# Two-layer transformer trunk with attention, spatial gating and convolutional feed-forward

A Trainium2 kernel in Tile, and a series of changes to it. Each change is traced through the code, then its result is given.

The kernel runs two layers over 512 tokens of width 1024, with the residual held in eight `x_sb` tiles. Weights stream from HBM in the order of `PLAN`: each chunk is loaded into a `wraw` tile and split into a high and a low F32R half in a `wspl` tile, and `mm3` multiplies halves on TensorE with three accumulating matmuls. In each layer the `vv` and `a1` projections come first, then the token string `PROG_AT` interleaves the `u` and `a2` projections, attention scores, softmax, transposes, gating and output projections, and the feed-forward follows. Working tiles come from `k2p` (25 slots of 2 KiB), `k8p` (8 slots of 8 KiB) and `psp` (8 PSUM banks). The scheduler orders all engines by tracked reads and writes of tiles, and a slot returns to its pool after the last access of the tile in it.

## The inputs

The reference program's inputs, by name, type and shape:

~~~text
x: float32 [1, 512, 1024]
attn_norm_g: float32 [2, 1024]
w_in: float32 [2, 1024, 1792]
q_norm_g: float32 [2, 64]
k_norm_g: float32 [2, 64]
sg_norm_g: float32 [2, 8, 64]
sg_w: float32 [2, 8, 128, 128]
sg_b: float32 [2, 8, 128]
attn_out_g: float32 [2, 512]
sg_out_g: float32 [2, 512]
w_o: float32 [2, 1024, 1024]
ffn_norm_g: float32 [2, 1024]
w_up: float32 [2, 1024, 5632]
conv_w: float32 [2, 3, 5632]
conv_b: float32 [2, 5632]
w_down: float32 [2, 2816, 1024]
~~~

## The kernel

This version passes the check below.

~~~python
from contextlib import ExitStack
import numpy as np
import concourse.bass as bass
import concourse.tile as tile
from concourse import mybir
from concourse.masks import make_identity
from concourse._compat import with_exitstack
F32 = mybir.dt.float32
F32R = mybir.dt.float32r
I32 = mybir.dt.int32
AF = mybir.ActivationFunctionType
ALU = mybir.AluOpType
AX = mybir.AxisListType
P = 128
S = 512
D = 1024
KT = D // P
NT = S // P
DEPTH = 2
HD = 64
NH = 8
NKV = 2
DFF = 2816
NCT = DFF // P
EPS = 1e-6
GROUPS = [8, 8, 4, 2]
GCOLS = [256, 256, 512, 1024]
RAW_BUFS, SPL_BUFS, K8_BUFS, K2_BUFS = 4, 6, 8, 25
AHEAD_LOAD, AHEAD_SPLIT = 6, 3
PROG_AT = """
U00 U01 U02 U03 U10 U12 U13 U20 U11 K U21 Q0 U22 U23 Q1 U30 U31 U32 U33 G0
G1 G3 C00 C01 C02 C10 C11 C03 C12 G2 A0 C13 M0 M3 M1 M2 N0 N1 N3 N2
T00 T01 C20 T10 C23 C21 n A1 T13 L0 T02 T03 A2 C22 T11 T12 L1 L2 A3 B
C30 C32 C31 C33 L3 T20 O0 O1 T22 T23 T21 T30 D0 T31 R0 R1 R2 R3 O2 T32
Q2 T33 O3 S C40 D1 C41 C42 C43 C50 C51 C52 C53 S T40 T41 T42 T43 Q3 T50
T51 T52 T53 O4 C60 C61 C62 C63 C70 C72 O5 S C71 T60 C73 T61 T62 T63 S q0
q1 q2 T70 T71 T72 T73 O6 O7 P0 P1 q3 S S P2 P3 r S Z0 Z1 S
Z2 Z3 Z4 Z5 Z6 Z7
"""
PK_AN, PK_FN, PK_AO, PK_SO, PK_SB, PK_CW, PK_CB, PK_N = 0, 8, 16, 20, 24, 32, 32 + 3 * 2 * NCT, 32 + 4 * 2 * NCT
IN_W = {"vv": 512, "a1": 512, "u": 512, "a2": 256}
IN_K = {"vv": 2, "a1": 2, "u": 2, "a2": 4}
def ffn_order():
    order = []
    ng = len(GROUPS)
    for g in range(ng):
        lo = sum(GROUPS[:g])
        for j in range(lo, lo + GROUPS[g]):
            order.append(("up", j))
            if g > 0 and j == lo + 1 and g < ng - 1:
                order.append(("dn", g - 1))
    order.append(("dn", ng - 2))
    order.append(("dn", ng - 1))
    return order
def chunk_plan():
    plan = []
    for l in range(DEPTH):
        for nm in ("vv", "a1", "u", "a2"):
            plan += [((nm, l, i), IN_K[nm] * IN_W[nm]) for i in range(KT // IN_K[nm])]
            if nm == "a2":
                plan.append((("ws", l, 0), NH * P))
        for nm in ("so", "ao"):
            plan += [((nm, l, c, i), 1024) for c in range(2) for i in range(2)]
        for kind, i in ffn_order():
            if kind == "up":
                plan += [(("up", l, i, h), 1024) for h in range(2)]
            else:
                n, w = GROUPS[i], GCOLS[i]
                plan += [(("dn", l, i, q, h), n * w // 2) for q in range(D // w) for h in range(2)]
    return plan
PLAN = chunk_plan()
CH = 1024
class WStream:
    def __init__(self, nc, wdram, raw_pool, split_pool, ahead_load, ahead_split):
        self.nc, self.w = nc, wdram
        self.raw_pool, self.split_pool = raw_pool, split_pool
        self.al, self.as_ = ahead_load, ahead_split
        self.offs = []
        o = 0
        for _, n in PLAN:
            self.offs.append(o)
            o += n
        self.raw, self.spl = {}, {}
        self.loaded = self.split = self.pos = 0
    def chunk(self, i):
        o, n = self.offs[i] * P, PLAN[i][1]
        return self.w[o:o + n * P].rearrange("(p n) -> p n", p=P)
    def load_to(self, n):
        while self.loaded < min(n, len(PLAN)):
            i = self.loaded
            n_el = PLAN[i][1]
            t = self.raw_pool.tile([P, CH], F32, name="wraw")
            self.nc.sync.dma_start(out=t[:, 0:n_el], in_=self.chunk(i))
            self.raw[i] = t
            self.loaded += 1
    def split_to(self, n):
        nc = self.nc
        while self.split < min(n, len(PLAN)):
            i = self.split
            key, n_el = PLAN[i]
            raw = self.raw.pop(i)
            t = self.split_pool.tile([P, 2, CH], F32R, name="wspl")
            pieces = 2 if i == 0 or pool_lo(key) else 1
            st = n_el // pieces
            for a in range(0, n_el, st):
                e = slice(a, a + st)
                nc.scalar.activation(out=t[:, 0, e], in_=raw[:, e], func=AF.Copy)
                lo = nc.gpsimd if pool_lo(key) else nc.vector
                lo.tensor_tensor(out=t[:, 1, e], in0=raw[:, e], in1=t[:, 0, e].bitcast(F32), op=ALU.subtract)
            self.spl[i] = t
            self.split += 1
    def advance(self):
        self.load_to(self.pos + 1 + self.as_)
        self.split_to(self.pos + 1 + self.as_)
        self.load_to(self.pos + 1 + self.al)
    def next(self, key):
        i = self.pos
        assert PLAN[i][0] == key, (PLAN[i][0], key)
        self.advance()
        self.pos += 1
        return self.spl.pop(i)
def pool_lo(key):
    return key[0] in POOL_LO
ROPE_ENG = (0, 0)
WARM = 8
POOL_LO = ("u", "a2", "so", "ao")
@with_exitstack
def trunk_kernel(ctx: ExitStack, tc: tile.TileContext, xT, wts, pk, gq, rope, out):
    nc = tc.nc
    V, A, G, T = nc.vector, nc.scalar, nc.gpsimd, nc.tensor
    const = ctx.enter_context(tc.tile_pool(name="const", bufs=1))
    xp = ctx.enter_context(tc.tile_pool(name="xp", bufs=1))
    rawp = ctx.enter_context(tc.tile_pool(name="rawp", bufs=RAW_BUFS))
    splp = ctx.enter_context(tc.tile_pool(name="splp", bufs=SPL_BUFS))
    k8p = ctx.enter_context(tc.tile_pool(name="k8p", bufs=K8_BUFS))
    k2p = ctx.enter_context(tc.tile_pool(name="k2p", bufs=K2_BUFS))
    tiny = ctx.enter_context(tc.tile_pool(name="tiny", bufs=1))
    psp = ctx.enter_context(tc.tile_pool(name="psp", bufs=8, space=bass.MemoryType.PSUM))
    def k2(name="k2", dt=F32):
        return k2p.tile([P, 512], dt, tag="k2", name=name)
    def k8(name="k8", dt=F32):
        return k8p.tile([P, 4, 512], dt, tag="k8", name=name)
    def ps(name="ps"):
        return psp.tile([P, 512], F32, tag="ps", name=name)
    def tn(n, name, dt=F32):
        return tiny.tile([P, n], dt, tag=f"tiny_{name}_{n}", name=name)
    ones = const.tile([P, P], F32, name="ones")
    V.memset(ones, 1.0)
    ones_r = const.tile([P, P], F32R, name="ones_r")
    G.tensor_copy(out=ones_r, in_=ones)
    warm = const.tile([P, 1], F32, name="warm")
    V.memset(warm, 0.0)
    A.activation(out=warm, in_=warm, func=AF.Gelu_apprx_tanh)
    x_sb = [xp.tile([P, 512], F32, name=f"x{d}") for d in range(KT)]
    ws = WStream(nc, wts, rawp, splp, ahead_load=AHEAD_LOAD, ahead_split=AHEAD_SPLIT)
    pk0 = const.tile([P, KT], F32, name="pk0")
    nc.scalar.dma_start(out=pk0, in_=pk[:, 0, PK_AN:PK_AN + KT])
    n0 = PLAN[0][1]
    raw0 = rawp.tile([P, CH], F32, name="wraw")
    for i in range(2):
        nc.sync.dma_start(out=x_sb[i], in_=xT[:, i, :])
        nc.sync.dma_start(out=raw0[:, i * n0 // 2:(i + 1) * n0 // 2], in_=ws.chunk(0)[:, i * n0 // 2:(i + 1) * n0 // 2])
    ws.raw[0] = raw0
    ws.loaded = 1
    for i in range(1, 4):
        nc.sync.dma_start(out=x_sb[2 * i], in_=xT[:, 2 * i, :])
        nc.sync.dma_start(out=x_sb[2 * i + 1], in_=xT[:, 2 * i + 1, :])
        ws.load_to(i + 1)
    ident = const.tile([P, P], F32, name="ident")
    make_identity(nc, ident)
    wb = ps("warmup")
    for i in range(WARM):
        T.matmul(wb[:, 0:P], lhsT=ones, rhs=ones, start=True, stop=True)
    pk_sb = const.tile([P, DEPTH, PK_N], F32, name="pk_sb")
    nc.sync.dma_start(out=pk_sb, in_=pk)
    def rsqrt(v, y, n, name):
        t = tn(n, name + "t", I32)
        a = tn(n, name + "a")
        V.tensor_scalar(out=t, in0=v.bitcast(I32), scalar1=1, scalar2=None, op0=ALU.logical_shift_right)
        V.tensor_scalar(out=y.bitcast(I32), in0=t, scalar1=-1, scalar2=0x5F3759DF, op0=ALU.mult, op1=ALU.add)
        for _ in range(3):
            V.tensor_tensor(out=a, in0=y, in1=y, op=ALU.mult)
            V.scalar_tensor_tensor(out=a, in0=a, scalar=-0.5, in1=v, op0=ALU.mult, op1=ALU.mult)
            V.scalar_tensor_tensor(out=y, in0=a, scalar=1.5, in1=y, op0=ALU.add, op1=ALU.mult)
    def sq_accumulate(acc, src, first):
        if first:
            A.activation(out=acc, in_=src, func=AF.Square)
        else:
            sq = k2("sq")
            A.activation(out=sq, in_=src, func=AF.Square)
            G.tensor_tensor(out=acc, in0=acc, in1=sq, op=ALU.add)
    def row_rsqrt(acc, width, name):
        bank = ps()
        for b in range(NT):
            T.matmul(bank[:, b:b + 1], lhsT=acc[:, b * P:(b + 1) * P], rhs=ones[:, 0:1], start=(b == 0), stop=(b == NT - 1))
        v = tn(NT, name + "v")
        V.tensor_scalar(out=v, in0=bank[:, 0:NT], scalar1=1.0 / width, scalar2=EPS, op0=ALU.mult, op1=ALU.add)
        r = tn(NT, name + "r")
        rsqrt(v, r, NT, name)
        return r
    def row_broadcast(r):
        rh, rl = tn(NT, "rh", F32R), tn(NT, "rl")
        V.tensor_copy(out=rh, in_=r)
        V.tensor_tensor(out=rl, in0=r, in1=rh.bitcast(F32), op=ALU.subtract)
        bank = ps()
        for i, part in enumerate((rh.bitcast(F32), rl)):
            diag = k2("diag", F32R).rearrange("p (b j) -> p b j", b=NT)
            V.tensor_tensor(out=diag, in0=ident.unsqueeze(1).to_broadcast([P, NT, P]),
                            in1=part.unsqueeze(2).to_broadcast([P, NT, P]), op=ALU.mult)
            T.matmul(bank, lhsT=ones_r, rhs=diag, start=(i == 0), stop=(i == 1))
        rb = k2("rb")
        A.activation(out=rb, in_=bank, func=AF.Copy)
        return rb
    def split_x(d, gcol):
        hi, lo = k2("xh", F32R), k2("xl", F32R)
        A.activation(out=hi, in_=x_sb[d], func=AF.Copy, scale=gcol)
        V.scalar_tensor_tensor(out=lo, in0=x_sb[d], scalar=gcol, in1=hi.bitcast(F32), op0=ALU.mult, op1=ALU.subtract)
        return hi, lo
    def mm3(out, lh, ll, rh, rl, start, stop):
        T.matmul(out, lhsT=lh, rhs=rh, start=start, stop=False)
        T.matmul(out, lhsT=lh, rhs=rl, start=False, stop=False)
        T.matmul(out, lhsT=ll, rhs=rh, start=False, stop=stop)
    xs = [None] * KT
    sqacc = None
    for l in range(DEPTH):
        def col(o):
            return pk_sb[:, l, o:o + 1]
        if l == 0:
            sqacc = k2("sqacc")
            for d in range(KT):
                if d % 2 == 0 and d > 0:
                    ws.split_to(d // 2 + 1)
                xs[d] = split_x(d, pk0[:, d:d + 1])
                if d == 0:
                    ws.split_to(1)
                if d > 0:
                    sq_accumulate(sqacc, x_sb[d - 1], d == 1)
            sq_accumulate(sqacc, x_sb[KT - 1], False)
        gq_sb = const.tile([P, P], F32, name="gq_sb")
        tc.keep_in_program_order(nc.sync.dma_start(out=gq_sb, in_=gq[l, 0:P].partition_broadcast(P)))
        sgn_bc = k2("sgn")
        tc.keep_in_program_order(nc.sync.dma_start(out=sgn_bc, in_=gq[l, P:640].partition_broadcast(P)))
        rope_sb = k2("rope").rearrange("p (t b d) -> p t b d", t=2, b=NT)
        tc.keep_in_program_order(nc.sync.dma_start(out=rope_sb, in_=rope))
        tab = const.tile([P, 4, NT, HD], F32, name="tab")
        for i, (g0, c) in enumerate(((0, 1.0), (64, -0.125))):
            gsl = gq_sb[:, g0:g0 + HD]
            if c != 1.0:
                G.tensor_scalar(out=gsl, in0=gsl, scalar1=c, scalar2=1.0, op0=ALU.mult, op1=ALU.mult)
            G.tensor_tensor(out=tab[:, 2 * i], in0=rope_sb[:, 0], in1=gsl.unsqueeze(1).to_broadcast([P, NT, HD]), op=ALU.mult)
            for hf in range(2):
                for sw in range(2):
                    o, s_ = hf * 32 + sw * 16, hf * 32 + (1 - sw) * 16
                    G.tensor_tensor(out=tab[:, 2 * i + 1, :, o:o + 16], in0=rope_sb[:, 1, :, o:o + 16],
                                    in1=gsl[:, s_:s_ + 16].unsqueeze(1).to_broadcast([P, NT, 16]), op=ALU.mult)
        def in_group(nm, korder, hooks=None):
            width = IN_W[nm]
            banks = [ps(f"{nm}_{b}") for b in range(NT)]
            for c in range(4):
                w = ws.next((nm, l, c))
                wv = w[:, :, 0:2 * width].rearrange("p t (k n) -> p t k n", k=2)
                if korder:
                    seq = [(k, b) for k in range(2) for b in range(NT)]
                else:
                    seq = [(k, b) for b in range(NT) for k in range(2)]
                if korder and c == 0:
                    hi, lo = xs[0]
                    for lt, rt, first in ((hi, 0, True), (lo, 0, False), (hi, 1, False)):
                        for b in range(NT):
                            T.matmul(banks[b][:, 0:width], lhsT=lt[:, b * P:(b + 1) * P], rhs=wv[:, rt, 0], start=first, stop=False)
                    seq = seq[NT:]
                for k, b in seq:
                    kt = c * 2 + k
                    hi, lo = xs[kt]
                    sl = slice(b * P, (b + 1) * P)
                    mm3(banks[b][:, 0:width], hi[:, sl], lo[:, sl], wv[:, 0, k], wv[:, 1, k], kt == 0, kt == KT - 1)
                if hooks and c in hooks:
                    hooks[c]()
            return banks
        def qk_stat(ssq, bank, b, nh):
            sq = k2("sq")
            A.activation(out=sq[:, 0:nh * HD], in_=bank[:, 0:nh * HD], func=AF.Square)
            V.reduce_sum(out=ssq[:, b * nh:(b + 1) * nh], in_=sq[:, 0:nh * HD].rearrange("p (h d) -> p h d", h=nh), axis=AX.X)
        def qk_norm(ssq, banks, nh, name):
            s3 = ssq.rearrange("p (b h) -> p b h", b=NT)
            V.tensor_tensor(out=s3, in0=s3, in1=r2.unsqueeze(2).to_broadcast([P, NT, nh]), op=ALU.mult)
            V.tensor_scalar(out=ssq, in0=ssq, scalar1=1.0 / HD, scalar2=EPS, op0=ALU.mult, op1=ALU.add)
            f = tn(NT * nh, name + "f")
            rsqrt(ssq, f, NT * nh, name)
            f3 = f.rearrange("p (b h) -> p b h", b=NT)
            V.tensor_tensor(out=f3, in0=f3, in1=r.unsqueeze(2).to_broadcast([P, NT, nh]), op=ALU.mult)
            qn = k8("qn")
            for b in range(NT):
                V.tensor_tensor(out=qn[:, b, 0:nh * HD].rearrange("p (h d) -> p h d", h=nh),
                                in0=banks[b][:, 0:nh * HD].rearrange("p (h d) -> p h d", h=nh),
                                in1=f[:, b * nh:(b + 1) * nh].unsqueeze(2).to_broadcast([P, nh, HD]), op=ALU.mult)
            return qn
        def rope_pair(eng, qn, h0, ti):
            src = qn[:, :, h0 * HD:(h0 + 2) * HD].rearrange("p b (h d) -> p b h d", h=2)
            rot, tmp = k2("rot"), k2("rtmp")
            r4 = rot.rearrange("p (b h d) -> p b h d", b=NT, h=2)
            t4 = tmp.rearrange("p (b h d) -> p b h d", b=NT, h=2)
            eng.tensor_tensor(out=r4, in0=src, in1=tab[:, 2 * ti].unsqueeze(2).to_broadcast([P, NT, 2, HD]), op=ALU.mult)
            for hf in range(2):
                for sw in range(2):
                    o, s_ = hf * 32 + sw * 16, hf * 32 + (1 - sw) * 16
                    eng.tensor_tensor(out=t4[:, :, :, o:o + 16], in0=src[:, :, :, s_:s_ + 16],
                                      in1=tab[:, 2 * ti + 1, :, o:o + 16].unsqueeze(2).to_broadcast([P, NT, 2, 16]), op=ALU.mult)
            eng.tensor_tensor(out=rot, in0=rot, in1=tmp, op=ALU.add)
            return rot
        def transpose4(rot):
            bank = ps("tr")
            for b in range(NT):
                T.transpose(bank[:, b * P:(b + 1) * P], rot[:, b * P:(b + 1) * P], ident)
            return bank
        lohalf, hihalf = slice(0, 64), slice(64, 128)
        qt = [None, None]
        qs = [None] * NH
        def q_stacks(pi, bank):
            for par in range(2):
                h = 2 * pi + par
                if h % 4 == 0:
                    qt[h // 4] = k8("qs", F32R)
                a, o = (lohalf, hihalf) if par == 0 else (hihalf, lohalf)
                st = qt[h // 4][:, h % 4]
                A.activation(out=st[a], in_=bank[a], func=AF.Copy)
                V.tensor_tensor(out=st[o], in0=bank[a], in1=st[a].bitcast(F32), op=ALU.subtract)
                qs[h] = st
        def k_stacks(bank):
            kt_ = k8("kk", F32R)
            res = []
            for par in range(2):
                a, o = (lohalf, hihalf) if par == 0 else (hihalf, lohalf)
                kh, kl = kt_[:, 2 * par], kt_[:, 2 * par + 1]
                for d_ in (a, o):
                    A.activation(out=kh[d_], in_=bank[a], func=AF.Copy)
                    V.tensor_tensor(out=kl[d_], in0=bank[a], in1=kh[a].bitcast(F32), op=ALU.subtract)
                res.append((kh, kl))
            return res
        vvx, kk, rots = {}, [], {}
        def vv_stat():
            vvg = vvx["g"]
            ss = tn(NT * NH, "ssv")
            for b in range(NT):
                sq = k2("sq")
                A.activation(out=sq, in_=vvg[:, b], func=AF.Square)
                V.reduce_sum(out=ss[:, b * NH:(b + 1) * NH], in_=sq.rearrange("p (h d) -> p h d", h=NH), axis=AX.X)
            V.tensor_scalar(out=ss, in0=ss, scalar1=1.0 / HD, scalar2=EPS, op0=ALU.mult, op1=ALU.add)
            vvx["r"] = tn(NT * NH, "rsv")
            rsqrt(ss, vvx["r"], NT * NH, "sv")
            vvx["h"], vvx["l"] = k8("vh", F32R), k8("vl", F32R)
        def vv_norm(b):
            vvg, rs, vh, vl = vvx["g"], vvx["r"], vvx["h"], vvx["l"]
            V.tensor_tensor(out=vvg[:, b].rearrange("p (h d) -> p h d", h=NH), in0=vvg[:, b].rearrange("p (h d) -> p h d", h=NH),
                            in1=rs[:, b * NH:(b + 1) * NH].unsqueeze(2).to_broadcast([P, NH, HD]), op=ALU.mult)
            G.tensor_tensor(out=vvg[:, b], in0=vvg[:, b], in1=sgn_bc, op=ALU.mult)
            A.activation(out=vh[:, b], in_=vvg[:, b], func=AF.Copy)
            V.tensor_tensor(out=vl[:, b], in0=vvg[:, b], in1=vh[:, b].bitcast(F32), op=ALU.subtract)
        vb = in_group("vv", True)
        r = row_rsqrt(sqacc, D, "rx")
        r2 = tn(NT, "r2")
        V.tensor_tensor(out=r2, in0=r, in1=r, op=ALU.mult)
        vvx["g"] = k8("vvg")
        for b in range(NT):
            A.activation(out=vvx["g"][:, b], in_=vb[b], func=AF.Gelu_apprx_tanh, scale=r[:, b:b + 1])
        vv_stat()
        for b in range(NT):
            vv_norm(b)
        ab = in_group("a1", False)
        ssq1 = tn(NT * 6, "qass")
        for b in range(NT):
            qk_stat(ssq1, ab[b], b, 6)
        qn1 = qk_norm(ssq1, ab, 6, "qa")
        vs = const.tile([P, NKV, NT, P], F32R, name="vs")
        for b in range(NT):
            vsrc = ab[b][:, 384:512].rearrange("p (h d) -> p h d", h=NKV)
            A.activation(out=vs[:, :, b, 0:HD], in_=vsrc, func=AF.Copy, scale=r[:, b:b + 1])
            V.scalar_tensor_tensor(out=vs[:, :, b, HD:P], in0=vsrc, scalar=r[:, b:b + 1], in1=vs[:, :, b, 0:HD].bitcast(F32),
                                   op0=ALU.mult, op1=ALU.subtract)
        krot = rope_pair(V, qn1, 0, 1)
        rots[0] = rope_pair(G, qn1, 2, 0)
        rots[1] = rope_pair(V, qn1, 4, 0)
        wa2 = []
        ssq2 = tn(NT * 4, "qbss")
        cb = []
        def a2_unit(b):
            if b == 0:
                wa2.extend(ws.next(("a2", l, c)).rearrange("p t (k n) -> p t k n", k=4) for c in range(2))
            cb.append(ps("a2"))
            for kt in range(KT):
                hi, lo = xs[kt]
                sl = slice(b * P, (b + 1) * P)
                w = wa2[kt // 4]
                mm3(cb[b][:, 0:256], hi[:, sl], lo[:, sl], w[:, 0, kt % 4], w[:, 1, kt % 4], kt == 0, kt == KT - 1)
        def a2_chain():
            rots["qn"] = qk_norm(ssq2, cb, 4, "qb")
        def a2_rope(i):
            rots[2 + i] = rope_pair(V if ROPE_ENG[i] else G, rots["qn"], 2 * i, 0)
        def scores(h, b):
            kh, kl = kk[h // 4]
            if b == 0:
                pts[h] = ({}, tiny.tile([P, NT], F32, tag="m4", name="m4", bufs=3), tiny.tile([P, NT], F32, tag="sm", name="sm", bufs=3))
            pt, m4, sm = pts[h]
            bank = ps("sc")
            lt = qs[h][:, b * P:(b + 1) * P]
            T.matmul(bank, lhsT=lt, rhs=kh, start=True, stop=False)
            T.matmul(bank, lhsT=lt, rhs=kl, start=False, stop=True)
            V.tensor_reduce(out=m4[:, b:b + 1], in_=bank, axis=AX.X, op=ALU.min)
            p = k2("p")
            A.activation(out=p, in_=bank, func=AF.Exp, scale=-1.0, bias=m4[:, b:b + 1], accum_out=sm[:, b:b + 1])
            V.reciprocal(out=sm[:, b:b + 1], in_=sm[:, b:b + 1])
            G.tensor_scalar(out=p, in0=p, scalar1=sm[:, b:b + 1], scalar2=1.0, op0=ALU.mult, op1=ALU.mult)
            pt[b] = p
        ats = []
        att = [None]
        asq = [None]
        pair = []
        pts, pT = {}, {}
        def tr_p(h, s):
            if s == 0:
                pT[h] = (k8("ph", F32R), k8("pl", F32R))
            ph, pl = pT[h]
            pt = pts[h][0]
            bank = ps("pT")
            for b in range(NT):
                T.transpose(bank[:, b * P:(b + 1) * P], pt[b][:, s * P:(s + 1) * P], ident)
            A.activation(out=ph[:, s], in_=bank, func=AF.Copy)
            V.tensor_tensor(out=pl[:, s], in0=bank, in1=ph[:, s].bitcast(F32), op=ALU.subtract)
        def pv(h):
            ph, pl = pT.pop(h)
            bank = ps("pv")
            for s in range(NT):
                T.matmul(bank, lhsT=vs[:, h // 4, s], rhs=ph[:, s], start=(s == 0), stop=False)
            for s in range(NT):
                T.matmul(bank, lhsT=vs[:, h // 4, s], rhs=pl[:, s], start=False, stop=(s == NT - 1))
            if h % 2 == 0:
                pair.append(k2("att"))
            at = pair[-1]
            a, o = (lohalf, hihalf) if h % 2 == 0 else (hihalf, lohalf)
            A.activation(out=at[a], in_=bank[o], func=AF.Copy)
            V.tensor_tensor(out=at[a], in0=at[a], in1=bank[a], op=ALU.add)
        def pair_split(pi):
            at = pair[pi]
            if pi % 2 == 0:
                att[0] = k8("ats", F32R)
            hi, lo = att[0][:, 2 * (pi % 2)], att[0][:, 2 * (pi % 2) + 1]
            A.activation(out=hi, in_=at, func=AF.Copy, scale=col(PK_AO + pi))
            V.scalar_tensor_tensor(out=lo, in0=at, scalar=col(PK_AO + pi), in1=hi.bitcast(F32), op0=ALU.mult, op1=ALU.subtract)
            ats.append((hi, lo))
        def pair_square(pi):
            at = pair[pi]
            if pi == 0:
                asq[0] = k2("asq")
                A.activation(out=asq[0], in_=at, func=AF.Square)
            else:
                sq = k2("sq")
                A.activation(out=sq, in_=at, func=AF.Square)
                V.tensor_tensor(out=asq[0], in0=asq[0], in1=sq, op=ALU.add)
        sgx = {}
        def mix(hp):
            if hp == 0:
                sgx["w"] = ws.next(("ws", l, 0)).rearrange("p t (h q) -> p t h q", h=NH)
            w, sgo, vh, vl = sgx["w"], vvx["u"], vvx["h"], vvx["l"]
            bank = ps("mix")
            for j in range(2):
                h = 2 * hp + j
                hs = slice(h * HD, (h + 1) * HD)
                mm3(bank[:, j * 256:(j + 1) * 256], w[:, 0, h], w[:, 1, h], vh[:, :, hs], vl[:, :, hs], True, True)
            for j in range(2):
                h = 2 * hp + j
                hs = slice(h * HD, (h + 1) * HD)
                V.scalar_tensor_tensor(out=sgo[:, :, hs], in0=bank[:, j * 256:(j + 1) * 256].rearrange("p (c d) -> p c d", c=NT),
                                       scalar=col(PK_SB + h), in1=sgo[:, :, hs], op0=ALU.add, op1=ALU.mult)
        sss = tn(NT, "sss")
        def sg_square(b):
            sq = k2("sq")
            A.activation(out=sq, in_=vvx["u"][:, b], func=AF.Square, accum_out=sss[:, b:b + 1])
        def sg_norm():
            V.tensor_scalar(out=sss, in0=sss, scalar1=1.0 / 512, scalar2=EPS, op0=ALU.mult, op1=ALU.add)
            sgx["r"] = tn(NT, "rsg")
            rsqrt(sss, sgx["r"], NT, "sg")
        def sg_scale(b):
            sgo = vvx["u"]
            V.tensor_scalar(out=sgo[:, b], in0=sgo[:, b], scalar1=sgx["r"][:, b:b + 1], scalar2=None, op0=ALU.mult)
        sgs = []
        def sg_tr(f):
            bank = ps("sgt")
            for b in range(NT):
                T.transpose(bank[:, b * P:(b + 1) * P], vvx["u"][:, b, f * P:(f + 1) * P], ident)
            hi, lo = k2("sgh", F32R), k2("sgl", F32R)
            A.activation(out=hi, in_=bank, func=AF.Copy, scale=col(PK_SO + f))
            V.scalar_tensor_tensor(out=lo, in0=bank, scalar=col(PK_SO + f), in1=hi.bitcast(F32), op0=ALU.mult, op1=ALU.subtract)
            sgs.append((hi, lo))
        wo = {}
        def out_mm(kind, dt, src):
            c = dt // 4
            if (kind, c) not in wo:
                wo[kind, c] = [ws.next((kind, l, c, i)).rearrange("p t (k n) -> p t k n", k=2) for i in range(2)]
            bank = ps(kind)
            cs = slice((dt % 4) * P, (dt % 4 + 1) * P)
            for f in range(4):
                wv = wo[kind, c][f // 2]
                mm3(bank, wv[:, 0, f % 2, cs], wv[:, 1, f % 2, cs], src[f][0], src[f][1], f == 0, f == 3)
            return bank
        nsg = [0]
        def sg_out():
            dt = nsg[0]
            nsg[0] += 1
            bank = out_mm("so", dt, sgs)
            V.tensor_tensor(out=x_sb[dt], in0=x_sb[dt], in1=bank, op=ALU.add)
        ub, wu = {}, []
        def u_unit(c, b):
            if b == 0:
                wu.append(ws.next(("u", l, c)).rearrange("p t (k n) -> p t k n", k=2))
            if c == 0:
                ub[b] = ps("u")
            for k in range(2):
                kt = 2 * c + k
                hi, lo = xs[kt]
                sl = slice(b * P, (b + 1) * P)
                mm3(ub[b], hi[:, sl], lo[:, sl], wu[c][:, 0, k], wu[c][:, 1, k], kt == 0, kt == KT - 1)
        def u_evac(b):
            if b == 0:
                vvx["u"] = k8("u")
            A.activation(out=vvx["u"][:, b], in_=ub[b], func=AF.Gelu_apprx_tanh, scale=r[:, b:b + 1])
        newxs = [None] * KT
        def ao_out(dt):
            nonlocal sqacc
            bank = out_mm("ao", dt, ats)
            if dt == 0:
                sgx["rb"] = row_broadcast(sgx["ra"])
                sqacc = k2("sqacc")
            tm = k2("aot")
            V.tensor_tensor(out=tm, in0=bank, in1=sgx["rb"], op=ALU.mult)
            V.tensor_tensor(out=x_sb[dt], in0=x_sb[dt], in1=tm, op=ALU.add)
            newxs[dt] = split_x(dt, col(PK_FN + dt))
            sq_accumulate(sqacc, x_sb[dt], dt == 0)
        steps = {
            "U": u_unit, "G": u_evac, "Z": ao_out,
            "K": lambda: kk.extend(k_stacks(transpose4(krot))),
            "Q": lambda n: q_stacks(n, transpose4(rots[n])),
            "C": scores, "T": tr_p, "O": pv,
            "A": lambda n: (a2_unit(n), qk_stat(ssq2, cb[n], n, 4)),
            "B": a2_chain, "D": a2_rope,
            "M": mix, "N": sg_square, "n": sg_norm, "L": sg_scale, "R": sg_tr, "S": sg_out,
            "P": pair_split, "q": pair_square,
            "r": lambda: sgx.update(ra=row_rsqrt(asq[0], 512, "ra")),
            "b": lambda: sgx.update(rb=row_broadcast(sgx["ra"])),
        }
        def run(prog):
            for tok in prog.split():
                steps[tok[0]](*(int(c) for c in tok[1:]))
        run(PROG_AT)
        xs = newxs
        rb, rf, held = [None], [None], [None]
        gt = {}
        gpair = [None]
        def up(j):
            banks = [ps("upg"), ps("upv")]
            wv = [ws.next(("up", l, j, hf)).rearrange("p t (k n) -> p t k n", k=4) for hf in range(2)]
            seq = [(k, i) for k in range(KT) for i in range(2)] if j == 0 else [(k, i) for i in range(2) for k in range(KT)]
            for n, (k, i) in enumerate(seq):
                cs = slice(i * P, (i + 1) * P)
                mm3(banks[i], wv[k // 4][:, 0, k % 4, cs], wv[k // 4][:, 1, k % 4, cs], xs[k][0], xs[k][1], k == 0, k == KT - 1)
                if j == 1 and n == KT - 1:
                    rb[0] = row_broadcast(rf[0])
                    up_post(0, held[0])
            if j == 0:
                rf[0] = row_rsqrt(sqacc, D, "rf")
                held[0] = banks
            else:
                up_post(j, banks)
        def up_post(j, banks):
            t = []
            ht = k8("ht")
            for i in range(2):
                ct = i * NCT + j
                h = ht[:, i]
                V.tensor_tensor(out=h, in0=banks[i], in1=rb[0], op=ALU.mult)
                tt = ht[:, 2 + i]
                A.activation(out=tt, in_=h, func=AF.Identity, scale=col(PK_CW + 2 * NCT + ct), bias=col(PK_CB + ct))
                V.scalar_tensor_tensor(out=tt[:, 1:S], in0=h[:, 0:S - 1], scalar=col(PK_CW + ct), in1=tt[:, 1:S],
                                       op0=ALU.mult, op1=ALU.add)
                V.scalar_tensor_tensor(out=tt[:, 0:S - 1], in0=h[:, 1:S], scalar=col(PK_CW + 4 * NCT + ct), in1=tt[:, 0:S - 1],
                                       op0=ALU.mult, op1=ALU.add)
                t.append(tt)
            A.activation(out=t[0], in_=t[0], func=AF.Silu)
            V.tensor_tensor(out=t[0], in0=t[0], in1=t[1], op=ALU.mult)
            if j % 2 == 0:
                gpair[0] = k8("g", F32R)
            hi, lo = gpair[0][:, 2 * (j % 2)], gpair[0][:, 2 * (j % 2) + 1]
            A.activation(out=hi, in_=t[0], func=AF.Copy)
            V.tensor_tensor(out=lo, in0=t[0], in1=hi.bitcast(F32), op=ALU.subtract)
            gt[j] = (hi, lo)
        def down(g):
            nonlocal sqacc, xs
            n, w = GROUPS[g], GCOLS[g]
            c0 = sum(GROUPS[:g])
            last = g == len(GROUPS) - 1
            nxt = [None] * KT
            for q in range(D // w):
                wv = [ws.next(("dn", l, g, q, hf))[:, :, 0:n * w // 2].rearrange("p t (k n) -> p t k n", k=n // 2) for hf in range(2)]
                for i in range(w // P):
                    dt = q * (w // P) + i
                    cs = slice(i * P, (i + 1) * P)
                    bank = ps("dn")
                    for c in range(n):
                        hi, lo = gt[c0 + c]
                        wc = wv[c // (n // 2)]
                        ci = c % (n // 2)
                        mm3(bank, wc[:, 0, ci, cs], wc[:, 1, ci, cs], hi, lo, c == 0, c == n - 1)
                    if last and l == DEPTH - 1 and dt == KT - 1:
                        for hs, eng in ((slice(0, 256), nc.sync), (slice(256, 512), nc.scalar)):
                            V.tensor_tensor(out=x_sb[dt][:, hs], in0=x_sb[dt][:, hs], in1=bank[:, hs], op=ALU.add)
                            eng.dma_start(out=out[:, dt, hs], in_=x_sb[dt][:, hs])
                        continue
                    V.tensor_tensor(out=x_sb[dt], in0=x_sb[dt], in1=bank, op=ALU.add)
                    if last:
                        if l == DEPTH - 1:
                            nc.sync.dma_start(out=out[:, dt, :], in_=x_sb[dt])
                        else:
                            gc = pk_sb[:, l + 1, PK_AN + dt:PK_AN + dt + 1]
                            nxt[dt] = split_x(dt, gc)
                            if dt == 0:
                                sqacc = k2("sqacc")
                            sq_accumulate(sqacc, x_sb[dt], dt == 0)
            if last and l < DEPTH - 1:
                xs = nxt
        for kind, i in ffn_order():
            if kind == "up":
                up(i)
            else:
                down(i)
def host_arrays(x, attn_norm_g, w_in, q_norm_g, k_norm_g, sg_norm_g, sg_w, sg_b,
                attn_out_g, sg_out_g, w_o, ffn_norm_g, w_up, conv_w, conv_b, w_down):
    f32 = np.float32
    (x, attn_norm_g, w_in, q_norm_g, k_norm_g, sg_norm_g, sg_w, sg_b, attn_out_g, sg_out_g, w_o, ffn_norm_g, w_up,
     conv_w, conv_b, w_down) = [np.asarray(a) for a in (
         x, attn_norm_g, w_in, q_norm_g, k_norm_g, sg_norm_g, sg_w, sg_b, attn_out_g, sg_out_g, w_o, ffn_norm_g, w_up,
         conv_w, conv_b, w_down)]
    xT = np.ascontiguousarray(x[0].T.reshape(KT, P, S).transpose(1, 0, 2))
    def blk(w):
        k, n = w.shape
        return w.reshape(k // P, P, n).transpose(1, 0, 2).reshape(P, -1)
    cols = {}
    for l in range(DEPTH):
        w = w_in[l]
        cols["a1", l] = np.concatenate([w[:, 512:640], w[:, 0:256], w[:, 640:768]], axis=1)
        cols["a2", l] = w[:, 256:512]
        cols["vv", l] = w[:, 1280:1792]
        cols["u", l] = w[:, 768:1280]
    wsT = sg_w.transpose(0, 3, 1, 2).reshape(DEPTH, P, NH * P)
    parts = []
    for key, n_el in PLAN:
        kind, l = key[0], key[1]
        if kind in IN_W:
            a = blk(cols[kind, l][key[2] * IN_K[kind] * P:(key[2] + 1) * IN_K[kind] * P])
        elif kind == "ws":
            a = wsT[l]
        elif kind in ("so", "ao"):
            r0 = (512 if kind == "so" else 0) + key[3] * 256
            a = blk(w_o[l][r0:r0 + 256, key[2] * 512:(key[2] + 1) * 512])
        elif kind == "up":
            j, hf = key[2], key[3]
            rows = w_up[l][hf * 512:(hf + 1) * 512]
            a = blk(np.concatenate([rows[:, j * P:(j + 1) * P], rows[:, DFF + j * P:DFF + (j + 1) * P]], axis=1))
        else:
            g, q, hf = key[2], key[3], key[4]
            n, w = GROUPS[g], GCOLS[g]
            r0 = (sum(GROUPS[:g]) + hf * (n // 2)) * P
            a = blk(w_down[l][r0:r0 + n // 2 * P, q * w:(q + 1) * w])
        assert a.shape == (P, n_el)
        parts.append(a.reshape(-1))
    wts = np.concatenate(parts)
    def cols_of(v):
        return v.reshape(-1, P).T
    pk = np.stack([np.concatenate(
        [cols_of(attn_norm_g[l]), cols_of(ffn_norm_g[l]), cols_of(attn_out_g[l]), cols_of(sg_out_g[l]), sg_b[l].T]
        + [cols_of(conv_w[l][t]) for t in range(3)] + [cols_of(conv_b[l])], axis=1) for l in range(DEPTH)], axis=1)
    gq = np.concatenate([q_norm_g, k_norm_g, sg_norm_g.reshape(DEPTH, -1)], axis=1)
    t = np.arange(S)
    inv = (f32(1.0) / np.power(f32(10000.0), np.arange(0, 32, 2, dtype=f32) / f32(32))).astype(f32)
    ang = [((t // 64).astype(f32)[:, None] * inv).astype(f32), ((t % 64).astype(f32)[:, None] * inv).astype(f32)]
    c = np.concatenate([np.cos(ang[0]), np.cos(ang[0]), np.cos(ang[1]), np.cos(ang[1])], axis=1)
    s = np.concatenate([-np.sin(ang[0]), np.sin(ang[0]), -np.sin(ang[1]), np.sin(ang[1])], axis=1)
    rope = np.stack([a.astype(f32).reshape(NT, P, HD).transpose(1, 0, 2) for a in (c, s)], axis=1)
    return {k: np.ascontiguousarray(v) for k, v in
            dict(xT=xT, wts=wts, pk=pk, gq=gq, rope=rope).items()}
_INS = ["xT", "wts", "pk", "gq", "rope"]
def build(arrays):
    import concourse.bacc as _bacc
    nc = _bacc.Bacc("TRN2", target_bir_lowering=False, num_devices=1)
    args = [nc.dram_tensor(f"in_{n}", arrays[n].shape, mybir.dt.from_np(arrays[n].dtype), kind="ExternalInput").ap()
            for n in _INS]
    args.append(nc.dram_tensor("out_y", (P, KT, S), F32, kind="ExternalOutput").ap())
    with tile.TileContext(nc) as tc:
        trunk_kernel(tc, *args)
    return nc
def kernel(**inputs):
    from concourse.bass_utils import run_bass_kernel_spmd as _run
    arrays = host_arrays(**inputs)
    nc = build(arrays)
    r = _run(nc, [{f"in_{n}": arrays[n] for n in _INS}], core_ids=[0])
    y = r.results[0]["out_y"]
    return np.ascontiguousarray(y.transpose(2, 1, 0).reshape(1, S, D))
~~~

## The check

Each version is built for the chip and then run in the instruction-level simulator with its race detector on. The run must end, and the outputs must be finite and agree with the reference within bounds. A version can fail by a data race (a PSUM bank conflict among them), a semaphore race, a deadlock, NaN or inf, wrong values, a read of memory that it has not written, or a refusal by the build. The simulator fills memory that was never written with NaN and refuses most reads of bytes that still belong to an earlier tile. Tile gives a tile its slot at its first write; tiles of one tag take their slots in the order in which the code first writes them, while other ready work may be reordered; a deadlock over slots is found when the kernel is built.

## Change 1, to the kernel above

~~~diff
--- before.py
+++ after.py
@@ -55,7 +55,7 @@
 def chunk_plan():
     plan = []
     for l in range(DEPTH):
-        for nm in ("vv", "a1", "u", "a2"):
+        for nm in ("a1", "vv", "u", "a2"):
             plan += [((nm, l, i), IN_K[nm] * IN_W[nm]) for i in range(KT // IN_K[nm])]
             if nm == "a2":
                 plan.append((("ws", l, 0), NH * P))
@@ -356,17 +356,10 @@
             G.tensor_tensor(out=vvg[:, b], in0=vvg[:, b], in1=sgn_bc, op=ALU.mult)
             A.activation(out=vh[:, b], in_=vvg[:, b], func=AF.Copy)
             V.tensor_tensor(out=vl[:, b], in0=vvg[:, b], in1=vh[:, b].bitcast(F32), op=ALU.subtract)
-        vb = in_group("vv", True)
+        ab = in_group("a1", True)
         r = row_rsqrt(sqacc, D, "rx")
         r2 = tn(NT, "r2")
         V.tensor_tensor(out=r2, in0=r, in1=r, op=ALU.mult)
-        vvx["g"] = k8("vvg")
-        for b in range(NT):
-            A.activation(out=vvx["g"][:, b], in_=vb[b], func=AF.Gelu_apprx_tanh, scale=r[:, b:b + 1])
-        vv_stat()
-        for b in range(NT):
-            vv_norm(b)
-        ab = in_group("a1", False)
         ssq1 = tn(NT * 6, "qass")
         for b in range(NT):
             qk_stat(ssq1, ab[b], b, 6)
@@ -380,6 +373,13 @@
         krot = rope_pair(V, qn1, 0, 1)
         rots[0] = rope_pair(G, qn1, 2, 0)
         rots[1] = rope_pair(V, qn1, 4, 0)
+        vb = in_group("vv", False)
+        vvx["g"] = k8("vvg")
+        for b in range(NT):
+            A.activation(out=vvx["g"][:, b], in_=vb[b], func=AF.Gelu_apprx_tanh, scale=r[:, b:b + 1])
+        vv_stat()
+        for b in range(NT):
+            vv_norm(b)
         wa2 = []
         ssq2 = tn(NT * 4, "qbss")
         cb = []
~~~

This change moves the `a1` projection, its q/k norms and its rope ahead of the `vv` projection, in both `chunk_plan` and the layer body. Two things are to be checked: whether the `k2` slots suffice while `xs`, `sgn_bc`, `krot` and `rots` are all held through the `vv` work, and whether the `ab` banks have their last reads ahead of the point where `psp` must supply the `vb` banks.

`xs` holds sixteen `k2` tiles, `sgn_bc` is one more, and the three `rope_pair` calls write three `rot` and three `rtmp` tiles: 16 + 1 + 6 = 23. `sqacc` has its last read in `row_rsqrt`, and `rope_sb` is only read to build `tab`, so both are gone by the end of `krot`. `vv_stat` needs one `sq` slot, which makes 24 of 25. `vv_norm` then finishes with `sgn_bc`, and `K`, `Q0` and `Q1` transpose the three rotated tiles, so `C00` meets the sixteen `xs` tiles alone.

`psp` has eight banks. `ab` takes four, and the one of `row_rsqrt` is drained by its `V.tensor_scalar`, so four are left for `vb` even with all of `ab` held. The reads of `ab`, in `qk_stat`, `qk_norm` and the two writes of `vs`, stand ahead of `in_group("vv", False)` and use `r`, `r2` and `a1` results only. None waits for `vb`, so the banks of the `U` steps follow.

`chunk_plan` lists `a1` first, as `ws.next` asserts, and both groups have width 512 and two k blocks per chunk.

Verdict: it passes the check.

Result: the version passed the check.

## Change 2, to the kernel above

~~~diff
--- before.py
+++ after.py
@@ -25,7 +25,7 @@
 EPS = 1e-6
 GROUPS = [8, 8, 4, 2]
 GCOLS = [256, 256, 512, 1024]
-RAW_BUFS, SPL_BUFS, K8_BUFS, K2_BUFS = 4, 6, 8, 25
+RAW_BUFS, SPL_BUFS, K8_BUFS, K2_BUFS = 5, 6, 8, 24
 AHEAD_LOAD, AHEAD_SPLIT = 6, 3
 PROG_AT = """
 U00 U01 U02 U03 U10 U12 U13 U20 U11 K U21 Q0 U22 U23 Q1 U30 U31 U32 U33 G0
@@ -100,12 +100,16 @@
             key, n_el = PLAN[i]
             raw = self.raw.pop(i)
             t = self.split_pool.tile([P, 2, CH], F32R, name="wspl")
-            pieces = 2 if i == 0 or pool_lo(key) else 1
+            pieces = 2 if i == 0 else 1
             st = n_el // pieces
             for a in range(0, n_el, st):
                 e = slice(a, a + st)
                 nc.scalar.activation(out=t[:, 0, e], in_=raw[:, e], func=AF.Copy)
-                lo = nc.gpsimd if pool_lo(key) else nc.vector
+                if key[0] in DMA_LO:
+                    nc.scalar.activation(out=t[:, 1, e], in_=raw[:, e], func=AF.Copy, scale=-1.0)
+                    nc.gpsimd.dma_start(out=t[:, 1, e].bitcast(F32), in_=raw[:, e], accum_op=ALU.add)
+                    continue
+                lo = nc.gpsimd if key[0] in POOL_LO else nc.vector
                 lo.tensor_tensor(out=t[:, 1, e], in0=raw[:, e], in1=t[:, 0, e].bitcast(F32), op=ALU.subtract)
             self.spl[i] = t
             self.split += 1
@@ -119,11 +123,10 @@
         self.advance()
         self.pos += 1
         return self.spl.pop(i)
-def pool_lo(key):
-    return key[0] in POOL_LO
 ROPE_ENG = (0, 0)
 WARM = 8
-POOL_LO = ("u", "a2", "so", "ao")
+POOL_LO = ()
+DMA_LO = ("a1", "u", "a2", "ws", "so", "ao", "up", "dn")
 @with_exitstack
 def trunk_kernel(ctx: ExitStack, tc: tile.TileContext, xT, wts, pk, gq, rope, out):
     nc = tc.nc
~~~

This change forms the low half of most weight chunks by a negated copy and an accumulating DMA, raises `RAW_BUFS` to 5 and lowers `K2_BUFS` to 24. Two things are to be checked: whether the accumulating DMA into `t[:, 1, e]` is ordered after the negated copy and before the matmuls, and whether all pools together fit the usable bytes of an SBUF partition.

ScalarE writes `t[:, 1, e]` with `scale=-1.0`, and `nc.gpsimd.dma_start` with `accum_op=ALU.add` then reads and rewrites the same slice. `mm3` reads it as the low operand. All three name one `wspl` tile, so the scheduler tracks both edges and places a wait on each. The order holds.

Bytes per partition follow from the tile shapes. `const` holds four tiles of 512 B, `pk_sb` of 1664 B, `tab` and `vs` of 4096 B each, and two tiles padded to 32 B: 11.69 KiB. `xp` takes 8 × 2 = 16, `rawp` 5 × 4 = 20, `splp` 6 × 8 = 48, `k8p` 8 × 8 = 64 and `k2p` 24 × 2 = 48 KiB. The sum is 207.69 KiB.

The Trainium skill, page "SBUF — State Buffer", gives about 208 KiB usable of the 224. `tiny` opens next and needs 25 × 32 + 4 × 128 + 4 × 96 + 4 × 64 = 1952 B, or 1.91 KiB, where about 0.3 is left. One `k2` slot fewer returns 2 KiB, while the fifth `wraw` slot costs 4. `tiny` cannot be placed.

Verdict: the build refuses it.

Result: the version was refused by the build.

~~~text
ValueError: Not enough space for pool "tiny" with 1.90625 kb per partition, max_allocated=0 in MemoryType.SB. There was 0.15625 kb per partition left
  Pool allocated at kernel.py:140
  line 705, in kernel: nc = build(arrays)
  line 700, in build: trunk_kernel(tc, *args)
~~~

## Change 3, to the kernel above

~~~diff
--- before.py
+++ after.py
@@ -25,7 +25,7 @@
 EPS = 1e-6
 GROUPS = [8, 8, 4, 2]
 GCOLS = [256, 256, 512, 1024]
-RAW_BUFS, SPL_BUFS, K8_BUFS, K2_BUFS = 4, 6, 8, 25
+RAW_BUFS, SPL_BUFS, K8_BUFS, K2_BUFS = 5, 6, 8, 23
 AHEAD_LOAD, AHEAD_SPLIT = 6, 3
 PROG_AT = """
 U00 U01 U02 U03 U10 U12 U13 U20 U11 K U21 Q0 U22 U23 Q1 U30 U31 U32 U33 G0
@@ -100,7 +100,7 @@
             key, n_el = PLAN[i]
             raw = self.raw.pop(i)
             t = self.split_pool.tile([P, 2, CH], F32R, name="wspl")
-            pieces = 2 if i == 0 or pool_lo(key) else 1
+            pieces = 2 if i == 0 else 1
             st = n_el // pieces
             for a in range(0, n_el, st):
                 e = slice(a, a + st)
~~~

This change sets `RAW_BUFS` to 5 and `K2_BUFS` to 23, and splits every weight chunk except the first in one piece. Two things are to be checked: whether 23 `k2` slots cover the largest set of `k2` tiles that must be live at once, and whether the one-piece split in `split_to` writes both halves of each `wspl` tile over all `n_el` columns.

The sixteen `xh` and `xl` tiles stay until `A3`, since each `a2_unit` reads all of `xs`. Ahead of `A0`, `PROG_AT` writes seven `p` tiles: `C00 C01 C02 C10 C11 C03 C12`. 16 + 7 = 23, so the `sq` in the `qk_stat` of `A0` needs a 24th slot, and the `p` of `C13` and all later ones queue behind it.

Head 0's four `p` tiles return after `T00` to `T03`. Banks of tag `ps` are first written in code order, and eight are stuck ahead of `T02`. `A0` and `A1` keep theirs until `B`. `C13`, `C20`, `C23` and `C21` wait for a `p` behind that `sq`. `T10` and `T13` need the `p` of `C13`. `T02` would be the ninth. Without it head 0's tiles stay; head 1's three wait for `C13`; `A2`, whose bank follows `T03`, cannot free `xs`. The circle is closed.

In `split_to`, one piece gives `st = n_el`, so a single `e` spans all columns, and both `t[:, 0, e]` and `t[:, 1, e]` are written. That place holds, but the schedule cannot be completed.

Verdict: it deadlocks.

Result: the version deadlocked.

~~~text
DeadlockException: Deadlock detected!
Tile sq_854 (needed by I-855, InstActivation from kernel.py::282) is waiting for a slot of tag 'k2' of pool 'k2p' (bufs=23); all of that tag's slots are held by p_764, p_772, p_780, p_790, p_798, p_806, p_814, xh_130, xh_139, xh_147, xh_154, xh_164, xh_171, xh_181, xh_188, xl_131, xl_140, xl_148, xl_155, xl_165, xl_172, xl_182, xl_189.
Tile wspl_1332 (needed by I-1333, InstActivation from kernel.py::107) is waiting for a slot of tag 'wspl' (without tag= or offset=, a tile's tag is its name) of pool 'splp' (bufs=6); all of that tag's slots are held by wspl_1327, wspl_634, wspl_657, wspl_819, wspl_824, wspl_865.
[cut]
~~~

## Change 4, to the kernel above

~~~diff
--- before.py
+++ after.py
@@ -100,12 +100,16 @@
             key, n_el = PLAN[i]
             raw = self.raw.pop(i)
             t = self.split_pool.tile([P, 2, CH], F32R, name="wspl")
-            pieces = 2 if i == 0 or pool_lo(key) else 1
+            pieces = 2 if i == 0 else 1
             st = n_el // pieces
             for a in range(0, n_el, st):
                 e = slice(a, a + st)
                 nc.scalar.activation(out=t[:, 0, e], in_=raw[:, e], func=AF.Copy)
-                lo = nc.gpsimd if pool_lo(key) else nc.vector
+                if key[0] in DMA_LO:
+                    nc.scalar.activation(out=t[:, 1, e], in_=raw[:, e], func=AF.Copy, scale=-1.0)
+                    nc.gpsimd.dma_start(out=t[:, 1, e].bitcast(F32), in_=raw[:, e], accum_op=ALU.add)
+                    continue
+                lo = nc.gpsimd if key[0] in POOL_LO else nc.vector
                 lo.tensor_tensor(out=t[:, 1, e], in0=raw[:, e], in1=t[:, 0, e].bitcast(F32), op=ALU.subtract)
             self.spl[i] = t
             self.split += 1
@@ -119,11 +123,10 @@
         self.advance()
         self.pos += 1
         return self.spl.pop(i)
-def pool_lo(key):
-    return key[0] in POOL_LO
 ROPE_ENG = (0, 0)
 WARM = 8
-POOL_LO = ("u", "a2", "so", "ao")
+POOL_LO = ()
+DMA_LO = ("a1", "u", "a2", "ws", "so", "ao", "up", "dn")
 @with_exitstack
 def trunk_kernel(ctx: ExitStack, tc: tile.TileContext, xT, wts, pk, gq, rope, out):
     nc = tc.nc
~~~

This change replaces the engine subtraction for most weight chunks with a negated copy into `t[:, 1, e]` and an accumulating DMA of `raw` onto it. Two things are to be checked: whether that DMA is ordered after the negated copy and before both the matmuls and the reuse of the `wraw` slot, and whether the sum stored through the `F32` bitcast is a valid `F32R` operand equal to `raw` minus the high half.

The ScalarE copy with `scale=-1.0` writes `t[:, 1, e]`, the DMA with `accum_op=ALU.add` reads and rewrites it, and `mm3` reads it. All of them name one `wspl` tile, through the bitcast too, so each edge gets a wait. The Trainium skill, page "DMA: Bandwidth & Descriptors", states that a DMA's full semaphore count means its data has landed and that accumulation needs the GpSimd queue, which `nc.gpsimd.dma_start` uses. `raw` has three readers, the two copies and the DMA; its slot is released after all three, so the next load into it waits for the DMA.

Both copies come from `raw` by `AF.Copy` into F32R and differ in sign only, so the second holds minus the high half. The bitcast makes both sides of the DMA F32, so nothing is cast, and the sum is `raw` minus the high half. The tile remains F32R for the matmul, and any bits the PE drops there are a rounding of an already small residue.

`vv` is not in `DMA_LO` and `POOL_LO` is empty, so `vv` is still subtracted on `nc.vector`.

Verdict: it passes the check.

Result: the version passed the check.

## Change 5, on top of change 4

~~~diff
--- before.py
+++ after.py
@@ -25,7 +25,7 @@
 EPS = 1e-6
 GROUPS = [8, 8, 4, 2]
 GCOLS = [256, 256, 512, 1024]
-RAW_BUFS, SPL_BUFS, K8_BUFS, K2_BUFS = 4, 6, 8, 25
+RAW_BUFS, SPL_BUFS, K8_BUFS, K2_BUFS = 6, 6, 8, 23
 AHEAD_LOAD, AHEAD_SPLIT = 6, 3
 PROG_AT = """
 U00 U01 U02 U03 U10 U12 U13 U20 U11 K U21 Q0 U22 U23 Q1 U30 U31 U32 U33 G0
~~~

This change raises `RAW_BUFS` from 4 to 6 and lowers `K2_BUFS` from 25 to 23. Two things are to be checked: whether 23 `k2` slots cover the largest set of `k2` tiles that must be live at once, and whether `rawp`, `k2p` and the other pools together fit the usable bytes of an SBUF partition.

At `A0` the sixteen `xs` tiles are held until `A3`, and `C00 C01 C02 C10 C11 C03 C12` have written seven `p` tiles: 23 slots. The `sq` of `A0` finds none. Head 0's `p` tiles need `T02`, but eight `ps` banks are stuck ahead of it: `A0` and `A1` until `B`, `C13`, `C20`, `C23` and `C21` behind that `sq`, and `T10` and `T13` on the `p` of `C13`. So 23 is one too few, and this is a fault.

It is not the one met first. Slots are handed out when the `TileContext` in `build` is left, after `trunk_kernel` has returned, while the pools are placed inside it. In KiB per partition, `const` takes 11.69, `xp` 16, `rawp` 6 × 4 = 24, `splp` 48 and `k8p` 64: 163.69 together.

The Trainium skill, page "SBUF — State Buffer", gives about 208 KiB usable, so about 44.3 are left. `k2p` asks for 23 × 2 = 46. Two more `wraw` slots cost 8 KiB and two fewer `k2` slots return 4. `k2p` cannot be placed.

Verdict: the build refuses it.

Result: the version was refused by the build.

~~~text
ValueError: Not enough space for pool "k2p" with 46 kb per partition, max_allocated=0 in MemoryType.SB. There was 44.15625 kb per partition left
  Pool allocated at kernel.py:139
  line 705, in kernel: nc = build(arrays)
  line 700, in build: trunk_kernel(tc, *args)
~~~

## Change 6, to the kernel above

~~~diff
--- before.py
+++ after.py
@@ -25,7 +25,7 @@
 EPS = 1e-6
 GROUPS = [8, 8, 4, 2]
 GCOLS = [256, 256, 512, 1024]
-RAW_BUFS, SPL_BUFS, K8_BUFS, K2_BUFS = 4, 6, 8, 25
+RAW_BUFS, SPL_BUFS, K8_BUFS, K2_BUFS = 5, 6, 8, 23
 AHEAD_LOAD, AHEAD_SPLIT = 6, 3
 PROG_AT = """
 U00 U01 U02 U03 U10 U12 U13 U20 U11 K U21 Q0 U22 U23 Q1 U30 U31 U32 U33 G0
~~~

This change raises `RAW_BUFS` from 4 to 5 and lowers `K2_BUFS` from 25 to 23. Two things are to be checked: whether the pools with the new counts fit the usable bytes of an SBUF partition, and whether 23 `k2` slots cover the largest set of `k2` tiles that must be live at once, given the order of their first writes.

In KiB per partition, `const` takes 11.69, `xp` 16, `rawp` 5 × 4 = 20, `splp` 6 × 8 = 48, `k8p` 8 × 8 = 64, `k2p` 23 × 2 = 46 and `tiny` 1.91. The sum is 207.59, and about 208 are usable. The pools fit.

`xs` keeps sixteen `k2` tiles until `A3`. The tokens `C00 C01 C02 C10 C11 C03 C12` write seven `p` tiles ahead of `A0`, which fills 23. First writes of a tag keep code order, so the `sq` of `A0`'s `qk_stat` stands next, and the `p` of `C13` and those after it stand behind it.

A slot returns when head 0's `p` tiles have been read by `T00` to `T03`. `T02` needs a `ps` bank, and eight come before it that cannot drain: `A0` and `A1`, read again by `B`; `C13`, `C20`, `C23` and `C21`, whose `Exp` needs a `p` behind the `sq`; `T10` and `T13`, which read the `p` of `C13`. `A2` follows `T03` in bank order, so `xs` is not released either. The `sq` waits for `T02`, `T02` for a bank, and the banks for the `sq`.

Verdict: it deadlocks.

Result: the version deadlocked.

~~~text
DeadlockException: Deadlock detected!
Tile sq_870 (needed by I-871, InstActivation from kernel.py::282) is waiting for a slot of tag 'k2' of pool 'k2p' (bufs=23); all of that tag's slots are held by p_776, p_784, p_792, p_802, p_810, p_818, p_826, xh_130, xh_139, xh_147, xh_154, xh_164, xh_171, xh_181, xh_188, xl_131, xl_140, xl_148, xl_155, xl_165, xl_172, xl_182, xl_189.
Tile wspl_1352 (needed by I-1353, InstActivation from kernel.py::107) is waiting for a slot of tag 'wspl' (without tag= or offset=, a tile's tag is its name) of pool 'splp' (bufs=6); all of that tag's slots are held by wspl_1345, wspl_642, wspl_667, wspl_831, wspl_838, wspl_881.
[cut]
~~~

## Change 7, to the kernel above

~~~diff
--- before.py
+++ after.py
@@ -408,9 +408,14 @@
             V.tensor_reduce(out=m4[:, b:b + 1], in_=bank, axis=AX.X, op=ALU.min)
             p = k2("p")
             A.activation(out=p, in_=bank, func=AF.Exp, scale=-1.0, bias=m4[:, b:b + 1], accum_out=sm[:, b:b + 1])
-            V.reciprocal(out=sm[:, b:b + 1], in_=sm[:, b:b + 1])
-            G.tensor_scalar(out=p, in0=p, scalar1=sm[:, b:b + 1], scalar2=1.0, op0=ALU.mult, op1=ALU.mult)
             pt[b] = p
+            if len(pt) % 2 == 0:
+                two = list(pt)[-2:]
+                c0, st = min(two), abs(two[0] - two[1])
+                pr = sm[:, c0:c0 + st + 1:st]
+                V.reciprocal(out=pr, in_=pr)
+                for c in two:
+                    G.tensor_scalar(out=pt[c], in0=pt[c], scalar1=sm[:, c:c + 1], scalar2=1.0, op0=ALU.mult, op1=ALU.mult)
         ats = []
         att = [None]
         asq = [None]
~~~

This change defers the reciprocal and scaling in `scores` until two blocks of a head are present, and takes both reciprocals through one strided slice of `sm`. Two things are to be checked: whether each `p` tile is scaled before `tr_p` reads it, and whether `pr` covers only the two columns of `sm` just written, for each order in which `PROG_AT` visits a head's blocks.

`pt[b] = p` now comes before the scaling, which runs when `len(pt)` is 2 and again when it is 4. `tr_p` reads all four blocks of a head, so a `T` token is safe once the head's fourth `C` token has passed. In `PROG_AT`, `C03` precedes `T00`, `C13` precedes `T10`, `C22` precedes `T20`, `C33` precedes `T30`, and heads 4 to 7 likewise finish with `C43`, `C53`, `C63` and `C73` ahead of their `T` tokens. Each transpose therefore depends on the `G.tensor_scalar` that wrote its `p`.

`list(pt)[-2:]` gives the last two blocks in insertion order. Heads 0, 1, 4, 5 and 6 run 0, 1, 2, 3, which gives slices `0:2:1` and `2:4:1`. Head 2 runs 0, 3, 1, 2: `0:4:3` is columns 0 and 3, and `1:3:1` is columns 1 and 2. Heads 3 and 7 run 0, 2, 1, 3: `0:3:2` and `1:4:2`. Every slice names exactly the two columns just filled through `accum_out`, so no column is inverted twice or unwritten, and `sm[:, c:c + 1]` scales the matching tile.

Verdict: it passes the check.

Result: the version passed the check.

## Change 8, on top of change 4

~~~diff
--- before.py
+++ after.py
@@ -25,7 +25,7 @@
 EPS = 1e-6
 GROUPS = [8, 8, 4, 2]
 GCOLS = [256, 256, 512, 1024]
-RAW_BUFS, SPL_BUFS, K8_BUFS, K2_BUFS = 4, 6, 8, 25
+RAW_BUFS, SPL_BUFS, K8_BUFS, K2_BUFS = 5, 6, 8, 23
 AHEAD_LOAD, AHEAD_SPLIT = 6, 3
 PROG_AT = """
 U00 U01 U02 U03 U10 U12 U13 U20 U11 K U21 Q0 U22 U23 Q1 U30 U31 U32 U33 G0
~~~

This change raises `RAW_BUFS` from 4 to 5 and lowers `K2_BUFS` from 25 to 23, with the accumulating-DMA split left as it is. Two things are to be checked: whether 23 `k2` slots cover the largest set of `k2` tiles that must be live at once, and whether each `wraw` slot stays held until its accumulating DMA has read it.

Before `A0`, `PROG_AT` has the seven score steps `C00 C01 C02 C10 C11 C03 C12`, each leaving a `p` tile for a later `T` step. `xs` holds sixteen more `k2` tiles, since `A0` to `A3` all read it. 7 + 16 = 23 takes every slot, and the next first write of the tag is the `sq` in `A0`'s `qk_stat`.

The `p` of `C13`, `C20`, `C23` and `C21` follow that `sq` in order, so those four score banks stay full. `T10` and `T13` read the `p` of `C13` and keep their banks. The banks of `A0` and `A1` stay until `B`. That is all eight of `psp`, and `T02` comes next in bank order. Only `T02` and `T03` complete the reads of head 0's `p` tiles, and `A2` stands behind them, so neither `p` nor `xs` returns a slot to the `sq`. The wait is circular.

At the other place, `raw` is read by two ScalarE copies and by the accumulating DMA. The release of its slot depends on all three, so a new load waits for the DMA. That holds, but it does not open the circle.

Verdict: it deadlocks.

Result: the version deadlocked.

~~~text
DeadlockException: Deadlock detected!
Tile sq_867 (needed by I-868, InstActivation from kernel.py::285) is waiting for a slot of tag 'k2' of pool 'k2p' (bufs=23); all of that tag's slots are held by p_775, p_783, p_791, p_801, p_809, p_817, p_825, xh_130, xh_139, xh_147, xh_154, xh_164, xh_171, xh_181, xh_188, xl_131, xl_140, xl_148, xl_155, xl_165, xl_172, xl_182, xl_189.
Tile wspl_1347 (needed by I-1348, InstActivation from kernel.py::107) is waiting for a slot of tag 'wspl' (without tag= or offset=, a tile's tag is its name) of pool 'splp' (bufs=6); all of that tag's slots are held by wspl_1341, wspl_642, wspl_666, wspl_830, wspl_836, wspl_878.
[cut]
~~~
